# A change to a kernel

A Trainium2 kernel in raw Bass. Each change is traced through the code before it is run; then its result is given, and at the end why.

## The inputs

From the reference program:

~~~python
D_MODEL = 1024
BATCH = 1
SEQ = 256
DEPTH = 2
N_A_LAYERS = DEPTH // 2
N_B_LAYERS = DEPTH - N_A_LAYERS
CHUNK = 128
A_EXPAND = 2
A_WIDTH = A_EXPAND * D_MODEL
A_GROUPS = 16
A_GROUP_DIM = A_WIDTH // A_GROUPS
HEAD_DIM = 64
N_Q_HEADS = D_MODEL // HEAD_DIM
N_KV_HEADS = max(1, N_Q_HEADS // 8)
Q_PER_KV = N_Q_HEADS // N_KV_HEADS
B_WIDTH = N_Q_HEADS * HEAD_DIM
KV_WIDTH = N_KV_HEADS * HEAD_DIM
WINDOW = 128
ROPE_THETA = 10000.0
EPS = 1e-5
DEPTH_2 = 1
N_HEADS_NA = 8
N_HEADS_DIL = 8
D_NA = N_HEADS_NA * HEAD_DIM
D_DIL = N_HEADS_DIL * HEAD_DIM
D_MIX = D_NA + D_DIL
GRID_W = 64
NA_ROWS_MAX = 8
NA_COLS = 16
DIL_CONFIGS = ((128, 1), (512, 4), (2048, 16))
Q_BLOCK = 128
PEER_HEADS = 8
PEER_NKEYS = 128
PEER_N = PEER_NKEYS * PEER_NKEYS
PEER_DKEY = 256
PEER_TOPK = 16
PEER_TOKEN_BLOCK = 128
EPS_2 = 1e-6
_drawn_inputs = setup_inputs
def setup_inputs(seed=0):
    out = dict(first_inputs(seed))
    for name, value in second_inputs(seed + 1).items():
        if name != "x":
            out[name + "_2"] = value
    return out
def setup_inputs(seed=0):
    import zlib
    import numpy as np
    out = dict(_drawn_inputs(seed))
    spreads = {}
    factors = {'a_norm_g': 2.884,
     'a_ln_g': 7.664,
     'a_ln_b': 7.675,
     'a_bs': 3.901,
     'kv_norm_g': 5.844,
     'b_kv': 2.689,
     'b_norm_g': 5.599,
     'b_bq': 6.683,
     'b_sinks': 2.951,
     'norm1_g_2': 3.843,
     'na_rpb_2': 2.723,
     'out_norm_na_g_2': 60.495,
     'out_norm_dil_g_2': 57.524,
     'final_g_2': 22.632,
     'norm2_g_2': 15.012}
    for name, (base, spread) in spreads.items():
        noise = np.random.default_rng([zlib.crc32(name.encode()), seed]).standard_normal(out[name].shape)
        drawn = base * np.exp(spread * noise) if base else spread * noise
        out[name] = __import__('jax').numpy.asarray(drawn.astype(out[name].dtype))
    for name, factor in factors.items():
        out[name] = (out[name] * factor).astype(out[name].dtype)
    return out
~~~

## The kernel

This version passes the check below. Parts that the changes do not touch are left out, as marked.

~~~python
from contextlib import ExitStack
import numpy as np
import concourse.bass as bass
# ... lines 4 to 9 stand in the diff
ACT = mybir.ActivationFunctionType
AX_X = mybir.AxisListType.X
P = 128
T = 256
NT = T // P
D = 1024
KC = D // P
CW = KC * P
AW = 2048
AG = AW // P
HD = 64
NPAIR = 8
NMOD = 6 * D // P
NK = 128
PH = 8
TOPK = 16
NEG = -1e30
EPS_A = 1e-5
EPS_B = 1e-6
RING = 4
C_V, C_UG = 0, AG
C_AOUT = C_UG + 2 * AG
C_KV = C_AOUT + 2 * KC
C_QG = C_KV + 2
C_BOUT = C_QG + 2 * NPAIR
C_V2 = C_BOUT + KC
C_QK = C_V2 + KC
C_COUT = C_QK + 2 * NPAIR
C_WQ = C_COUT + KC
TOP = 24
EARLY = TOP + T // 8
C_U = C_WQ + 2 * PH
C_V1 = C_U + EARLY
C_UV = C_V1 + EARLY
LATE = NK - EARLY
NCHUNK = C_UV + 2 * LATE
assert C_WQ % RING == 2 and EARLY % RING == 0 and C_UV % RING == 2
V_AG, V_KG, V_BG, V_BQ, V_BK, V_N1, V_N2 = 0, 8, 16, 24, 32, 33, 41
V_ADAB, V_OG = 49, 49 + NMOD
V_FG = V_OG + 8
NVEC = V_FG + 8
V_BV = NVEC
# ... lines 52 to 57 stand in the diff
    return C_QK + 2 * m - (m < 2)
def v2_chunk(n):
    return C_V2 + n if n < 7 else C_QK + 3
VB_CHUNK = C_QG + 3
class Chain:
    def __init__(self, eng, sem):
        self.eng, self.sem, self.n = eng, sem, 0
    def mark(self, ins):
        self.n += 1
        ins.then_inc(self.sem, 1)
        return self.n
    def after(self, n):
        self.eng.wait_ge(self.sem, n)
    def __call__(self, ins):
        self.after(self.mark(ins))
def up(c, g=None, per=1):
    return c if g is None else g * per + c
def tiles(view, c, g=None, per=1, width=1):
    if g is None:
        return view[:, c:c + width]
    n = view.shape[1] // per * per
    grouped = view[:, 0:n].rearrange("p (g j) n -> p g j n", j=per)
    return grouped[:, bass.ds(g + c // per, 1), c % per:c % per + width].rearrange("p a j n -> p (a j) n")
def column(view, c, g=None, per=1):
    if g is None:
        return view[:, c:c + 1]
    n = view.shape[1] // per * per
    return view[:, 0:n].rearrange("p (g j) -> p g j", j=per)[:, bass.ds(g + c // per, 1), c % per]
def two_block_kernel(nc, stream, xT, vecs, cI, cB, rows, wsT, adaT, att_bias, skT, spill, out):
    with ExitStack() as ctx:
        def sb(name, shape, dt=F32):
            return ctx.enter_context(nc.sbuf_tensor(name, shape, dt))
        def sem(name):
            return ctx.enter_context(nc.semaphore(name))
        raw = sb("raw", [P, RING, CW])
        WH = sb("WH", [P, RING, CW], F32R)
        WL = sb("WL", [P, RING, CW], F32R)
        X1 = sb("X1", [P, 2, KC, T], F32R)
        X1H, X1L = X1[:, 0], X1[:, 1]
        idio = sb("idio", [P, 2 * P])
        ident, iota = idio[:, 0:P], idio[:, P:2 * P]
        ones = sb("ones", [P, P])
        vec = sb("vec", [P, NVEC + 1])
        small = sb("small", [P, 168])
        tmp = [sb(f"tmp{i}", [P, T]) for i in range(6)]
        base_wv = nc.sbuf_base
        wvH = sb("wvH", [P, 2, T], F32R)
        wvL = sb("wvL", [P, 2, T], F32R)
        hot_more = sb("hot_more", [P, 6 * NK])
        base = nc.sbuf_base
        A = sb("A", [P, NK, T])
        assert nc.lookup_mloc(A).addr == base and nc.lookup_mloc(wvH).addr == base_wv
        base_hot = nc.lookup_mloc(tmp[3]).addr
# ... lines 111 to 118 stand in the diff
        def at(name, kib, shape, dt=F32):
            off = int(kib * 1024)
            assert off + int(np.prod(shape[1:])) * 4 <= T * NK * 4, name
            return nc.alloc_sbuf_tensor_at(name, shape, dt, offset=base + off)
        x = at("x", 0, [P, KC, T])
        uR = at("uR", 8, [P, 2, T])
        X2H = at("X2H", 8, [P, KC, T], F32R)
        X2L = at("X2L", 16, [P, KC, T], F32R)
        XGH = at("XGH", 8, [P, KC, T + 2], F32R)
        XGL = at("XGL", 16.25, [P, KC, T + 2], F32R)
        vF = at("vF", 32, [P, KC, T + 2])
        YH = at("YH", 24, [P, AG, T], F32R)
        YL = at("YL", 40, [P, AG, T], F32R)
        ada = at("ada", 56, [P, 2, D])
        cb = at("cb", 64, [P, D])
        V = at("V", 68, [P, NT, AW])
        sq0 = at("sq0", 24, [P, KC, T])
        xg0 = at("xg0", 32, [P, KC, T])
        lng = at("lng", 84, [P, AG, P])
        lnb = at("lnb", 92, [P, AG, P])
        ws = at("ws", 100, [P, AG, P])
        bsb = at("bsb", 108, [P, AG, P])
        cBt = at("cBt", 116, [P, 8 * P])
        perm, cosT, sinT = cBt[:, 0:P], cBt[:, P:3 * P], cBt[:, 3 * P:5 * P]
        mask = cBt[:, 5 * P:8 * P]
        R = at("R", 120.5, [P, 2, T])
        nm = at("nm", 122.5, [P, T])
        nt = at("nt", 123.5, [P, T])
        vst = at("vst", 124.5, [P, NT, 8, 6])
        sinkb = at("sinkb", 125, [P, NPAIR, 4])
        minus_sink = at("minus_sink", 125.25, [P, NPAIR, 4])
        vs = at("vs", 125.75, [P, 2, T])
        sgate = at("sgate", 68, [P, NPAIR, T])
        oT = at("oT", 68, [P, NPAIR, T])
# ... lines 153 to 171 left out
        sc = at("sc", 70, [P, 2, NT, NK])
# ... lines 173 to 180 left out
        sk = at("sk", 99, [P, 2, NK])
        sc2 = at("sc2", 90, [P, NT, NK])
# ... lines 183 to 188 left out
        fgr = at("fgr", 12, [P, D])
        yo = at("yo", 16, [P, NT, D])
        unread = at("unread", 32, [P, NT, D])
        sqf = at("sqf", 24, [P, NT, D])
        modT, mod = small[:, 0:NMOD], small[:, NMOD:2 * NMOD]
        s1, s2 = small[:, 96:104], small[:, 104:112]
        rtok = small[:, 112:116]
        mx, negm, dsk = small[:, 116:120], small[:, 120:124], small[:, 124:128]
        small_es = small[:, 128:136].rearrange("p (a k) -> p a k", a=2)
        small_den = small[:, 136:144].rearrange("p (a k) -> p a k", a=2)
        small_rc = small[:, 144:152].rearrange("p (a k) -> p a k", a=2)
        mv = small[:, 152:156]
        rstd, st0, st1 = small[:, 156:158], small[:, 158:160], small[:, 160:162]
        st2, fsum = small[:, 162:163], small[:, 163:166]
        ps = ctx.enter_context(nc.psum_tensor("ps", [P, 8, 512], F32))
        gate_l, i1_l, i2_l = ps[:, 2, 0:T], ps[:, 2, T:2 * T], ps[:, 3, 0:T]
        v_second = ps[:, 4, 0:T].rearrange("p (r k) -> p r k", k=TOPK)
        i_second = ps[:, 4, T:2 * T].rearrange("p (r k) -> p r k", k=TOPK)
        place_key = ps[:, 5, 0:T].rearrange("p (r k) -> p r k", k=TOPK)
        first_u = ps[:, 6, 0:T].bitcast(U32).rearrange("p (r k) -> p r k", k=TOPK)
        second_u = ps[:, 6, T:2 * T].bitcast(U32).rearrange("p (r k) -> p r k", k=TOPK)
        raw_in = [sem(f"raw_in{i}") for i in range(RING)]
        h_done, l_done, chunk_done = sem("h_done"), sem("l_done"), sem("chunk_done")
        vec_in, c_in, a_in, b_in, sk_in = sem("vec_in"), sem("c_in"), sem("a_in"), sem("b_in"), sem("sk_in")
        x_in = [sem(f"x_in{i}") for i in range(2)]
        first_in = [sem(f"first_in{i}") for i in range(2)]
        half_high, half_low = sem("half_high"), sem("half_low")
        ada_in = [sem(f"ada_in{i}") for i in range(2)]
        bias_in = [sem(f"bias_in{i}") for i in range(2)]
        ada_used = sem("ada_used")
        dve_link, act_link = sem("dve_link"), sem("act_link")
        sum_ready, psn_ready, m_ready, root_ready, r_ready = (
            sem("sum_ready"), sem("psn_ready"), sem("m_ready"), sem("root_ready"), sem("r_ready"))
# ... lines 222 to 227 stand in the diff
        v_out, st_done = sem("v_out"), sem("st_done")
        ln_m, ln_root, xhat_ready = sem("ln_m"), sem("ln_root"), sem("xhat_ready")
        ws_ready, vs_ready, sv_mm = sem("ws_ready"), sem("vs_ready"), sem("sv_mm")
        ur_ready, th_ready = sem("ur_ready"), sem("th_ready")
        gr_ready, sg_ready, svb_ready = sem("gr_ready"), sem("sg_ready"), sem("svb_ready")
        k_ready, v_ready = sem("k_ready"), sem("v_ready")
        vt_ready, vt_mm, vf_ready, sink_ready = sem("vt_ready"), sem("vt_mm"), sem("vf_ready"), sem("sink_ready")
        shift_high, shift_low, near_ready = sem("shift_high"), sem("shift_low"), sem("near_ready")
        qb_ready, rope_mm, rope_s, rope_c, q_ready = (
            sem("qb_ready"), sem("rope_mm"), sem("rope_s"), sem("rope_c"), sem("q_ready"))
        s_mm, s_ready, mx_ready, negm_ready, dsk_ready = (
            sem("s_mm"), sem("s_ready"), sem("mx_ready"), sem("negm_ready"), sem("dsk_ready"))
        p_ready, es_ready, den_ready, rc_ready = sem("p_ready"), sem("es_ready"), sem("den_ready"), sem("rc_ready")
        pt_mm, pt_ready, o_mm, on_ready, ot_mm, ot_done = (
            sem("pt_mm"), sem("pt_ready"), sem("o_mm"), sem("on_ready"), sem("ot_mm"), sem("ot_done"))
        gate_ready = sem("gate_ready")
        qt_ready, sc_mm, sc_ready, sc_used = sem("qt_ready"), sem("sc_mm"), sem("sc_ready"), sem("sc_used")
        tr_mm, spill_done = sem("tr_mm"), sem("spill_done")
        lists_ready, lt_mm, lt_ready, exp_in, exp_ready = (
            sem("lists_ready"), sem("lt_mm"), sem("lt_ready"), sem("exp_in"), sem("exp_ready"))
        hot2_ready = [sem(f"hot2_ready{i}") for i in range(2)]
        gm_ready, prod_ready, eq_ready = sem("gm_ready"), sem("prod_ready"), sem("eq_ready")
        dist_ready, dist2_ready = sem("dist_ready"), sem("dist2_ready")
        hot_ready, gate_mm, gate_out = sem("hot_ready"), sem("gate_mm"), sem("gate_out")
        half_ready, pre_ready, gelu_ready, w_ready, wh_ready, wl_ready = (
            sem("half_ready"), sem("pre_ready"), sem("gelu_ready"), sem("w_ready"), sem("wh_ready"), sem("wl_ready"))
        z_ready, first_out = sem("z_ready"), sem("first_out")
        token_done, first_high, first_low = sem("token_done"), sem("first_high"), sem("first_low")
        fin_in, fy_ready, fsum_ready, out_ready, out_done = (
            sem("fin_in"), sem("fy_ready"), sem("fsum_ready"), sem("out_ready"), sem("out_done"))
        ada_sum, ln_r, t_ready, mxs_ready = sem("ada_sum"), sem("ln_r"), sem("t_ready"), sem("mxs_ready")
        vg_ready, mg_ready, acc_clear, diag_ready = (
            sem("vg_ready"), sem("mg_ready"), sem("acc_clear"), sem("diag_ready"))
# ... lines 261 to 264 left out
        def _(sp):
# ... lines 266 to 276 left out
            def half_tiles(i):
                pair, half = i % 4, slice(i // 4 * 512, i // 4 * 512 + 512)
                return stream[C_COUT + 2 * pair:C_COUT + 2 * pair + 2].rearrange("a p n -> p a n")[:, :, half]
# ... lines 280 to 305 left out
            for k, loads in enumerate(later):
                for j in range(RING):
                    load(RING * (k + 1) + j)
                    if j == 1:
                        for dst, src, done in loads:
                            sp.dma_start(dst, src).then_inc(done, 16)
# ... lines 312 to 344 left out
        iota4 = iota.unsqueeze(1).broadcast_to([P, 4, NK])
        def of_four(row, e, half):
            return row[:, 8 * e + 4 * half:8 * e + 4 * half + 4].unsqueeze(2).broadcast_to([P, 4, NK])
# ... lines 348 to 358 left out
        def in_place(e):
            return TOP + e
        def gate_bank(e):
            return 4 + 2 * (e % 2)
        ROUNDS = T // 8
        @block.scalar
        def _(act):
# ... lines 366 to 368 left out
            def load_ada(n, g=None):
                act.wait_ge(ada_used, up(n - 1, g, 2))
                src = adaT[n:n + 1].rearrange("a p n -> p a n") if g is None else ada_pairs[n % 2][:, bass.ds(g + n // 2, 1), :]
                act.dma_start(ada[:, n % 2:n % 2 + 1, :], src).then_inc(ada_in[n % 2], 16)
            def load_bias(m, g=None):
                act.wait_ge(s_ready, up(8 + m - 1, g, 2))
                src = att_bias[m:m + 1].rearrange("a p n -> p a n") if g is None else bias_pairs[m % 2][:, bass.ds(g + m // 2, 1), :]
                act.dma_start(bias[:, m % 2:m % 2 + 1, :], src).then_inc(bias_in[m % 2], 16)
            def hi(c, g=None):
# ... lines 378 to 381 left out
                act.activation(WH[:, slot, :], raw[:, slot, :], ACT.Copy).then_inc(h_done, 1)
# ... lines 383 to 391 left out
            for half, came, done in ((slice(0, CW // 2), first_in, half_high), (slice(CW // 2, CW), raw_in, h_done)):
                for c in range(2):
                    act.wait_ge(came[c], 16)
                    act.activation(WH[:, c, half], raw[:, c, half], ACT.Copy).then_inc(done, 1)
                act.wait_ge(vec_in, 16)
                k0 = half.start // P
                act.wait_ge(x_in[k0 // 4], 16)
                for kc in range(k0, k0 + 4):
                    act.activation(X1H[:, kc, :], x[:, kc, :], ACT.Copy,
                                   scale=vec[:, V_AG + kc:V_AG + kc + 1]).then_inc(xh_ready, 1)
# ... lines 402 to 406 left out
            def v_step(q):
                act.wait_ge(chunk_done, 2 * q + 2)
                for t in range(NT):
                    act.activation(V[:, t, q * T:(q + 1) * T], ps[:, q % 2 * 2 + t, 0:T], ACT.Copy).then_inc(v_out, 1)
# ... lines 411 to 425 left out
            def y_high(n, g=None):
                act.wait_ge(yf_ready, up(n + 1, g, 2))
                act.activation(tiles(YH, n, g, 2), tmp[4 + n % 2][:, :].unsqueeze(1), ACT.Copy).then_inc(yh_ready, 1)
# ... lines 429 to 445 left out
            def sq_gained(n, g=None):
# ... lines 447 to 450 left out
                act.activation(tmp[3][:, :].unsqueeze(1), tiles(x, n, g, 4), ACT.Square,
                               scale=column(vec[:, V_FG:V_FG + 8], n, g, 4)).then_inc(sq_ready, 1)
            def sq_tile(k, src, ready, value, n, g, per):
# ... lines 454 to 456 left out
                act.activation(tmp[4][:, :].unsqueeze(1), tiles(src, n, g, per), ACT.Square).then_inc(sq_ready, 1)
            def aout_after(n, g=None):
                for i, XH in enumerate((X1H, X2H)):
                    act.wait_ge(xg_ready, up(2 * n + i + 1, g, 4))
                    act.activation(tiles(XH, n, g, 2), tmp[2 * i + n % 2][:, :].unsqueeze(1),
                                   ACT.Copy).then_inc(xh_ready, 1)
# ... lines 463 to 481 left out
            act.activation(R[:, 1, :], ps[:, 7, T:2 * T], ACT.Copy).then_inc(spread_out, 1)
            hi(C_KV + 4)
            def exps(p, g, sinks):
# ... lines 485 to 490 left out
                for h in range(2):
                    for t in range(NT):
                        k = 2 * h + t
                        keys = (slice(0, P), slice(P, 3 * P))[t] if sinks else slice(t * T, (t + 1) * T)
                        act.activation(pr_h[:, h, keys], s_h[:, h, keys], ACT.Exp, bias=negm[:, k:k + 1], scale=-1.0,
# ... lines 496 to 498 left out
            def pt_out(p, g, blocks):
# ... lines 500 to 502 left out
                for h in range(2):
                    act.activation(pT[:, h, 0:blocks, :].rearrange("p k t -> p (k t)"), ps[:, 6 + h, 0:blocks * P],
                                   ACT.Copy).then_inc(pt_ready, 1)
            def swa_step(m, g=None):
                if m < 8:
                    hi(C_QG + 3 + 2 * m, g)
                    if g is None and m == 2:
                        act.wait_ge(vt_mm, 1)
                        act.activation(vB[:, :, :].rearrange("p t d -> p (t d)"), ps[:, 2, T:2 * T],
                                       ACT.Copy).then_inc(v_ready, 1)
# ... lines 513 to 516 left out
                if g is not None or m >= 3:
                    act.wait_ge(yf_ready, up(AG + m - 2, g, 2))
                    act.activation(tiles(YH, m - 2, g, 2), tmp[4 + (m + 1) % 2][:, :].unsqueeze(1),
                                   ACT.Copy).then_inc(yh_ready, 1)
# ... lines 521 to 541 left out
            act.activation(XGH[:, :, T:T + 2], mod[:, 0:8].unsqueeze(2).broadcast_to([P, KC, 2]), ACT.Copy)\
                .then_inc(shift_high, 1)
            def gained_high(n):
                act.wait_ge(xg_ready, 2 * KC + n + 1)
                act.activation(XGH[:, n, 0:T], tmp[n % 2][:, :], ACT.Copy).then_inc(xh_ready, 1)
# ... lines 547 to 549 left out
                act.activation(tmp[3][:, :], x[:, n, :], ACT.Square,
                               scale=vec[:, V_FG + n:V_FG + n + 1]).then_inc(sq_ready, 1)
# ... lines 552 to 561 left out
            def vf_out(n, bank):
                act.wait_ge(chunk_done, v2_chunk(n) + 1)
                act.activation(vF[:, n, :], ps[:, bank, 0:T + 2], ACT.Copy).then_inc(vf_ready, 1)
            def v_token(n, bank):
                act.wait_ge(vt_mm, n + 2)
                act.wait_ge(rtok_ready, 2)
                for t in range(NT):
                    act.activation(vC[:, t, n * P:(n + 1) * P], ps[:, bank, t * P:(t + 1) * P], ACT.Copy,
                                   scale=rtok[:, 2 + t:3 + t]).then_inc(v_out, 1)
# ... lines 571 to 595 left out
            def mix_step(m, g=None):
                if m < 8:
# ... lines 598 to 600 left out
                    act.activation(qs[:, m % 2, :], ps[:, m % 2, 0:T], ACT.Copy).then_inc(qt_ready, 1)
# ... lines 602 to 632 left out
            def norm_high(n):
                act.wait_ge(yf_ready, AG + 8 + n + 1)
                act.activation(YH[:, 1 + n, :], gained_out[n], ACT.Copy).then_inc(yh_ready, 1)
            steps(act, mix_step, 8)
            exps(15, None, False)
            for h, turned in enumerate(((pt_first, 1), (pt_mm, 16))):
# ... lines 639 to 641 left out
                act.activation(pT[:, h, 0:4, :].rearrange("p k t -> p (k t)"), ps[:, 6 + h, 0:4 * P],
                               ACT.Copy).then_inc(pt_ready, 1)
# ... lines 644 to 646 left out
            act.activation(small[:, 167:168], vec[:, 0:1], ACT.Sqrt, scale=0.0).then_inc(act_link, 1)
# ... lines 648 to 670 left out
            for i in range(2):
                link.mark(act.activation(g2b[:, i * 512:i * 512 + 512], ps[:, 2 + i, :], ACT.Copy))
            def xtok_out(i, turned):
                act.wait_ge(tr_mm, turned)
                link.mark(act.activation(xtok[:, i // 2, i % 2 * 512:i % 2 * 512 + 512], ps[:, xtok_bank(i), :], ACT.Copy))
# ... lines 676 to 687 left out
            def qt_out(n, g=None):
                act.wait_ge(chunk_done, up(C_WQ + 1 + n, g, 4))
                if g is not None or n >= 2:
                    act.wait_ge(sc_mm, up(n - 1, g, 4))
                act.activation(qt[:, n % 2, :], ps[:, n % 2, 0:T], ACT.Copy).then_inc(qt_ready, 1)
            def sc_out(n, g=None):
                act.wait_ge(sc_mm, up(n + 1, g, 4))
                if g is not None or n >= 2:
                    act.wait_ge(sc_used, up(2 * n - 2, g, 8))
                act.activation(sc[:, n % 2, :, :].rearrange("p t n -> p (t n)"), ps[:, 2 + n % 2, 0:T],
                               ACT.Copy).then_inc(sc_ready, 1)
            def wq_step(n, g=None):
                hi(C_WQ + 3 + n, g)
                qt_out(n, g)
                if g is not None or n >= 1:
                    sc_out(n - 1, g)
            for n in range(4):
                wq_step(n)
            with act.Fori(1, 4) as g:
                for n in range(4):
                    wq_step(n, g)
            def early_gelu(j, g=None):
                act.wait_ge(chunk_done, up(C_U + j + 1, g, 4))
                act.activation(tiles(A, j, g, 4), ps[:, j % 2:j % 2 + 1, 0:T], ACT.Gelu).then_inc(gelu_ready, 1)
            def early_step(j, g=None):
                hi(C_U + 3 + j, g)
                early_gelu(j, g)
                if g is None and j == 0:
                    sc_out(2 * PH - 1)
            fours(act, TOP - 8, early_step)
            act.wait_ge(exp_in, 1)
            act.activation(best[:, :, :], best[:, :, :], ACT.Exp).then_inc(exp_ready, 1)
            for j in range(TOP - 8, TOP - 1):
# ... lines 721 to 726 stand in the diff
                o = O2b[:, e % 2, :, :].rearrange("p k n -> p (k n)")
                act.wait_ge(dist_ready, e + 1)
                act.activation(o, o, ACT.Square).then_inc(dist2_ready, 1)
                act.wait_ge(dist2_ready, e + 1)
                act.activation(o, o, ACT.Relu, bias=ones[:, 0:1], scale=-1.0).then_inc(hot2_ready[1], 1)
            def gates_out(e):
# ... lines 733 to 739 stand in the diff
                ins = act.activation(ps[:, j % 2, 0:n], ps[:, j % 2, 0:n], ACT.Gelu)
                if n < T:
                    ins = act.activation(A[:, j, n:T], ps[:, j % 2, n:T], ACT.Gelu)
                ins.then_inc(gelu_ready, 1)
            hot_second(0)
            early_gelu(TOP - 1)
            for e in range(ROUNDS):
                hi(C_U + TOP + 3 + e)
                if e + 1 < ROUNDS:
                    hot_second(e + 1)
                gates_out(e)
                gelu_round(e)
                if e == 20:
                    act.wait_ge(gm_ready, ROUNDS // 2)
                    act.activation(firstH[:, :, :], A[:, 0:2, 0:P], ACT.Copy).then_inc(first_high, 1)
            act.wait_ge(gm_ready, ROUNDS)
            act.wait_ge(prod_ready, ROUNDS)
            def early_down(j, g=None):
                if g is not None or j >= 2:
                    act.wait_ge(chunk_done, up(C_V1 + j - 1, g, 4))
                act.activation(wvH[:, j % 2:j % 2 + 1, :], tiles(A, j, g, 4), ACT.Copy).then_inc(wh_ready, 1)
                if g is not None or j >= 1:
                    hi(C_V1 + 2 + j, g)
            fours(act, EARLY, early_down)
            hi(C_UV + 2)
            def gelu(i, g=None):
                act.wait_ge(chunk_done, up_done(i) if g is None else up(C_UV + 2 * i, g, 4))
                if g is not None or i >= 2:
                    act.wait_ge(wl_ready, up(EARLY + i - 1, g, 2))
                act.activation(tmp[i % 2][:, :], ps[:, i % 2, T:2 * T], ACT.Copy).then_inc(half_ready, 1)
                act.wait_ge(pre_ready, up(i + 1, g, 2))
                act.activation(tmp[i % 2][:, :], tmp[i % 2][:, :], ACT.Gelu).then_inc(gelu_ready, 1)
            def w_high(i, g=None):
                act.wait_ge(w_ready, up(i + 1, g, 2))
                if i == LATE - 1:
                    act.activation(lastH[:, :], tmp[2 + i % 2][:, :], ACT.Copy).then_inc(wh_ready, 1)
                    return
                act.wait_ge(chunk_done, down_done(i - 2) if g is None else up(C_UV + 2 * i - 1, g, 4))
                act.activation(wvH[:, i % 2, :], tmp[2 + i % 2][:, :], ACT.Copy).then_inc(wh_ready, 1)
# ... lines 779 to 802 left out
            act.activation(small[:, 167:168], vec[:, 0:1], ACT.Sqrt, scale=0.0).then_inc(act_link, 1)
            def last_square(k, src, dst):
                act.wait_ge(fy_ready, k + 1)
                act.activation(dst, src, ACT.Square, scale=D ** -0.5, accum_out=fsum[:, k:k + 1]).then_inc(fsum_ready, 1)
# ... lines 807 to 816 left out
            act.activation(yo[:, 0, :], sqf[:, 0, :], ACT.Copy, scale=rstd[:, 0:1]).then_inc(first_out, 1)
# ... lines 818 to 820 left out
        def _(dve):
            link = Chain(dve, dve_link)
            def lo(c, g=None):
# ... lines 824 to 827 left out
                dve.tensor_tensor(WL[:, slot, :], raw[:, slot, :], WH[:, slot, :].bitcast(F32),
                                  ALU.subtract).then_inc(l_done, 1)
# ... lines 830 to 851 left out
            for half, high, done in ((slice(0, CW // 2), half_high, half_low), (slice(CW // 2, CW), h_done, l_done)):
                for c in range(2):
                    dve.wait_ge(high, c + 1)
                    dve.tensor_tensor(WL[:, c, half], raw[:, c, half], WH[:, c, half].bitcast(F32),
                                      ALU.subtract).then_inc(done, 1)
                dve.wait_ge(vec_in, 16)
                k0 = half.start // P
                dve.wait_ge(x_in[k0 // 4], 16)
                for kc in range(k0, k0 + 4):
                    dve.wait_ge(xh_ready, kc + 1)
                    dve.scalar_tensor_tensor(out=X1L[:, kc, :], in0=x[:, kc, :], scalar=vec[:, V_AG + kc:V_AG + kc + 1],
                                             in1=X1H[:, kc, :].bitcast(F32), op0=ALU.mult,
                                             op1=ALU.subtract).then_inc(xl_ready, 1)
# ... lines 865 to 899 left out
            for cols in (slice(0, 2 * P), slice(2 * P, AW)):
                for t in range(NT):
                    dve.tensor_scalar(V[:, t, cols], V[:, t, cols], mv[:, 2 * t:2 * t + 1], rstd[:, t:t + 1],
                                      ALU.subtract, ALU.mult).then_inc(xhat_ready, 1)
# ... lines 904 to 906 left out
            def y_low(n, count, src, g, per):
                dve.wait_ge(yh_ready, up(count + 1, g, per))
                dve.tensor_tensor(tiles(YL, n, g, per), src, tiles(YH, n, g, per).bitcast(F32),
                                  ALU.subtract).then_inc(yl_ready, 1)
# ... lines 911 to 939 left out
            def x_low(XL, XH, n, count, src, g, per, cper):
                dve.wait_ge(xh_ready, up(count + 1, g, cper))
                dve.tensor_tensor(tiles(XL, n, g, per), src, tiles(XH, n, g, per).bitcast(F32),
                                  ALU.subtract).then_inc(xl_ready, 1)
# ... lines 944 to 1000 left out
            def soft_in(p, g, sinks, between=None):
# ... lines 1002 to 1011 left out
                dve.scalar_tensor_tensor(out=s_h[:, :, 0:n], in0=ps[:, 4:6, 0:n], scalar=-HD ** -0.5, in1=b,
                                         op0=ALU.mult, op1=ALU.subtract).then_inc(s_ready, 1)
# ... lines 1014 to 1109 left out
            dve.tensor_tensor(XGL[:, :, T:T + 2], mod[:, 0:8].unsqueeze(2).broadcast_to([P, KC, 2]),
                              XGH[:, :, T:T + 2].bitcast(F32), ALU.subtract).then_inc(shift_low, 1)
            def gained_low(n):
                dve.wait_ge(xh_ready, 3 * KC + n + 1)
                dve.tensor_tensor(XGL[:, n, 0:T], tmp[n % 2][:, :], XGH[:, n, 0:T].bitcast(F32),
                                  ALU.subtract).then_inc(xl_ready, 1)
# ... lines 1116 to 1140 left out
            def modulated(k, gains, shifts, r, after=lambda kc: None):
                def low(kc):
                    dve.wait_ge(xh_ready, (4 + k) * KC + kc + 1)
                    dve.scalar_tensor_tensor(out=X1L[:, kc, :], in0=F[:, kc, :], scalar=shifts[:, kc:kc + 1],
                                             in1=X1H[:, kc, :].bitcast(F32), op0=ALU.add,
                                             op1=ALU.subtract).then_inc(xl_ready, 1)
# ... lines 1147 to 1291 left out
            steps_ = [(a, a + 1, ROWS[a], STARTS[a]) for a in range(8)] + [(8, TOPK, 1, STARTS[8])]
            for a, b, n, at0 in steps_:
                w = n * (b - a)
                va, ia = vr[:, :, 0, a:b], ir[:, :, 0, a:b]
                vb, ib = v_second[:, :, 0:n], i_second[:, :, 0:n]
                if n > 1:
                    va, ia = va.broadcast_to([P, R16, n]), ia.broadcast_to([P, R16, n])
                elif b - a > 1:
                    vb, ib = vb.broadcast_to([P, R16, b - a]), ib.broadcast_to([P, R16, b - a])
                link.mark(dve.tensor_tensor(cand[:, :, at0:at0 + w], va, vb, ALU.add))
                link.mark(dve.scalar_tensor_tensor(out=cid[:, :, at0:at0 + w], in0=ia, scalar=float(NK), in1=ib,
                                                   op0=ALU.mult, op1=ALU.add))
            link.after(link.n)
            for r in range(1, R16, 2):
                rs = (r - 1, r)
                last = top16([cand[:, k, :] for k in rs], [sc2[:, k % 2, 0:NCAND] for k in rs],
                             [best[:, k, :] for k in rs], [pos[:, k, :] for k in rs], link)
            link.after(last)
            link(dve.tensor_copy(zsum[:, :], best[:, :, 0]))
            dve.tensor_tensor(best[:, :, :], best[:, :, :], zsum[:, :].unsqueeze(2).broadcast_to([P, R16, TOPK]),
                              ALU.subtract).then_inc(exp_in, 1)
            link.mark(dve.tensor_scalar(place_key, pos[:, :, :], float(NK * NK), None, ALU.mult))
            link(dve.scalar_tensor_tensor(out=cid[:, :, :], in0=iota[:, 0:NCAND].unsqueeze(1).broadcast_to([P, R16, NCAND]),
                                          scalar=float(NK * NK), in1=cid[:, :, :], op0=ALU.mult, op1=ALU.add))
            link(dve.tensor_tensor(below[:, :, :, :], cid[:, :, :].unsqueeze(2).broadcast_to([P, R16, TOPK, NCAND]),
                                   place_key.unsqueeze(3).broadcast_to([P, R16, TOPK, NCAND]), ALU.subtract))
            link(dve.tensor_reduce(pos[:, :, :], below[:, :, :, :].bitcast(U32), AX_X, ALU.min))
            link.mark(dve.tensor_scalar(first_u, pos[:, :, :], 7, None, ALU.logical_shift_right))
            link(dve.tensor_scalar(second_u, pos[:, :, :], NK - 1, None, ALU.bitwise_and))
            link.mark(dve.tensor_copy(i1[:, :, :], first_u))
            link(dve.tensor_copy(i2[:, :, :], second_u))
            dve.wait_ge(exp_ready, 1)
            link(dve.tensor_reduce(zsum[:, :], best[:, :, :], AX_X, ALU.add))
            link(dve.reciprocal(zsum[:, :], zsum[:, :]))
# ... lines 1326 to 1338 stand in the diff
                dve.wait_ge(gate_out, m + 1)
                dve.tensor_tensor(A[:, j, 0:n], A[:, j, 0:n], ps[:, j % 2, 0:n], ALU.mult).then_inc(prod_ready, 1)
            def hot_first(e, half):
                if e >= 1:
                    dve.wait_ge(gate_mm, 2 * e - 1 + half)
                dve.tensor_tensor(O1[:, 4 * half:4 * half + 4, :], iota4, of_four(i1_l, e, half),
                                  ALU.is_equal).then_inc(eq_ready, 1)
# ... lines 1346 to 1351 stand in the diff
                dve.tensor_tensor(O2a[:, :, :], iota4, of_four(i2_l, e, 0), ALU.is_equal).then_inc(hot2_ready[0], 1)
                hot_gated(e, 0)
                hot_first(e, 1)
                if e >= 2:
                    product_round(e - 2)
                hot_gated(e, 1)
                if e >= 1:
                    gated_round(e - 1)
                if e == 24:
                    dve.wait_ge(first_high, 1)
                    dve.tensor_tensor(firstL[:, :, :], A[:, 0:2, 0:P], firstH[:, :, :].bitcast(F32),
                                      ALU.subtract).then_inc(first_low, 1)
            gated_round(ROUNDS - 1)
            product_round(ROUNDS - 2)
            product_round(ROUNDS - 1)
            dve.wait_ge(gm_ready, ROUNDS)
            dve.wait_ge(prod_ready, ROUNDS)
            dve.wait_ge(l_done, C_V1 + 3)
            def early_down(j, g=None):
                dve.wait_ge(wh_ready, up(j + 1, g, 4))
                if g is not None or j >= 2:
                    dve.wait_ge(chunk_done, up(C_V1 + j - 1, g, 4))
                dve.tensor_tensor(wvL[:, j % 2:j % 2 + 1, :], tiles(A, j, g, 4),
                                  wvH[:, j % 2:j % 2 + 1, :].bitcast(F32), ALU.subtract).then_inc(wl_ready, 1)
                if g is not None or j >= 1:
                    lo(C_V1 + 2 + j, g)
            fours(dve, EARLY, early_down)
            lo(C_UV + 2)
            def up_sum(i, g=None):
                dve.wait_ge(half_ready, up(i + 1, g, 2))
                dve.tensor_tensor(tmp[i % 2][:, :], ps[:, i % 2, 0:T], tmp[i % 2][:, :],
                                  ALU.add).then_inc(pre_ready, 1)
            def gated(i, g=None):
                up_sum(i, g)
# ... lines 1386 to 1390 left out
            def w_low(i, g=None):
                dve.wait_ge(wh_ready, up(EARLY + i + 1, g, 2))
                if i == LATE - 1:
                    dve.tensor_tensor(lastL[:, :], tmp[2 + i % 2][:, :], lastH[:, :].bitcast(F32),
                                      ALU.subtract).then_inc(wl_ready, 1)
                    return
                dve.wait_ge(chunk_done, down_done(i - 2) if g is None else up(C_UV + 2 * i - 1, g, 4))
                dve.tensor_tensor(wvL[:, i % 2, :], tmp[2 + i % 2][:, :], wvH[:, i % 2, :].bitcast(F32),
                                  ALU.subtract).then_inc(wl_ready, 1)
# ... lines 1400 to 1453 left out
        def _(pool):
# ... lines 1455 to 1465 left out
            def v_affine(n, g=None):
                if g is not None or n >= 2:
                    pool.wait_ge(sv_mm, up(n - 1, g, 2))
                src = Vg[:, n] if g is None else \
# ... lines 1470 to 1472 left out
                pool.tensor_tensor(dst, src, tiles(lng, n, g, 2).broadcast_to([P, NT, P]), ALU.mult)\
# ... lines 1474 to 1562 left out
            def pool_low(c, g=None):
                slot = c % RING
                pool.wait_ge(h_done, up(c + 1, g, RING))
                pool.tensor_tensor(WL[:, slot, :], raw[:, slot, :], WH[:, slot, :].bitcast(F32),
                                   ALU.subtract).then_inc(l_done, 1)
# ... lines 1568 to 1571 left out
            def distance(e):
                if e >= 2:
                    pool.wait_ge(gate_mm, 2 * e - 2)
                pool.tensor_tensor(O2b[:, e % 2, :, :], iota4, of_four(tmp[2], e, 1), ALU.subtract).then_inc(dist_ready, 1)
# ... lines 1576 to 1586 left out
        def _(pe):
# ... lines 1588 to 1965 left out
            def token_sums(first, last, squares, adds):
                pe.wait_ge(sacc_done, adds)
                for i, part in enumerate((*first, last)):
                    pe.wait_ge(sq_ready, squares - len(first) + i)
                    for t in range(NT):
                        mm = pe.matmul(ps[:, 7, t:t + 1], part[:, t * P:(t + 1) * P], ones[:, 0:1], start=(i == 0 and t == 0),
                                       stop=(part is last), skip_group_check=True)
# ... lines 1973 to 2033 left out
                                       stop=(kc == KC - 1 and i == 2))
                    if kc == KC - 1:
                        mm.then_inc(chunk_done, 1)
            pe.wait_ge(act_link, 4)
            key_scores(0)
            for n in range(2, 4):
                wq_step(n)
            with pe.Fori(1, 4) as g:
                for n in range(4):
                    wq_step(n, g)
            def early_up(j, g=None):
                if g is not None or j >= 2:
                    pe.wait_ge(gelu_ready, up(j - 1, g, 4))
                else:
                    pe.wait_ge(qt_ready, 8 + 2 * PH - 1 + j)
                feature_tile(C_U + j, g, j % 2, X1H, X1L)
                if g is None and j == 0:
                    key_scores(2 * PH - 1)
            fours(pe, TOP - 4, early_up)
            for j in range(TOP - 4, TOP - 1):
                early_up(j)
            pe.wait_ge(lists_ready, 1)
            for row, src in ((gate_l, best), (i1_l, i1), (i2_l, i2)):
                for t in range(NT):
                    mm = pe.transpose(row[:, t * P:(t + 1) * P],
                                      src[:, t * PH:(t + 1) * PH, :].rearrange("p h k -> p (h k)"), ident)
            mm.then_inc(lt_mm, 1)
            early_up(TOP - 1)
            for e in range(ROUNDS):
                if e >= 2:
                    pe.wait_ge(gm_ready, e - 1)
                    pe.wait_ge(gate_out, e - 1)
                for n in range(8):
                    half, k = n // 4, n % 4
# ... lines 2068 to 2075 stand in the diff
                if e >= 2:
                    pe.wait_ge(prod_ready, e - 1)
                feature_tile(C_U + TOP + e, None, (TOP + e) % 2, X1H, X1L)
            def first_down(j):
                slot = (C_V1 + j) % RING
                pe.wait_ge(l_done, C_V1 + j + 1)
                for h in range(2):
                    hs = slice(h * 512, (h + 1) * 512)
                    for i, (a, b) in enumerate(((firstH, WH), (firstH, WL), (firstL, WH))):
                        pe.matmul(ps[:, 4 + h, :], a[:, j, :], b[:, slot, hs], start=(j == 0 and i == 0), stop=False,
                                  skip_group_check=True)
            def down(j, c, g=None, per=2, first=False, ts=range(NT)):
                pe.wait_ge(l_done, up(c + 1, g, RING))
                pe.wait_ge(wl_ready, up(j + 1, g, per))
                slot = c % RING
                for t in ts:
                    ts_ = slice(t * P, (t + 1) * P)
                    for h in range(2):
                        hs = slice(h * 512, (h + 1) * 512)
                        for i, (a, b) in enumerate(((wvH, WH), (wvH, WL), (wvL, WH))):
                            mm = pe.matmul(ps[:, 4 + 2 * t + h, :], a[:, j % 2, ts_], b[:, slot, hs],
                                           start=(first and i == 0), stop=False,
                                           skip_group_check=True)
                mm.then_inc(chunk_done, 1)
            def up_tile(i, c, g=None):
                if g is not None or i >= 2:
                    pe.wait_ge(pre_ready, up(i - 1, g, 2))
                pe.wait_ge(l_done, up(c + 1, g, RING))
                wh, wl = weight(WH, c % RING), weight(WL, c % RING)
                for kc in range(KC):
                    pe.matmul(ps[:, i % 2, :].rearrange("p (x t) -> p x t", x=2), wh(kc), X1[:, :, kc, :],
                              start=(kc == 0), stop=False, skip_group_check=True)
                    mm = pe.matmul(ps[:, i % 2, 0:T], wl(kc), X1H[:, kc, :], start=False, stop=(kc == KC - 1),
                                   skip_group_check=True)
                mm.then_inc(chunk_done, 1)
            pe.wait_ge(gm_ready, ROUNDS - 1)
            pe.wait_ge(gate_out, ROUNDS - 1)
# ... lines 2113 to 2115 left out
            pe.wait_ge(gm_ready, ROUNDS)
            pe.wait_ge(gate_out, ROUNDS)
# ... lines 2118 to 2128 left out
            down(NK - 5, NCHUNK - 8)
            for i in range(3):
                up_tile(LATE - 3 + i, NCHUNK - 7 + i)
            down(NK - 4, NCHUNK - 4)
            def last_down(j, t, h):
                c = NCHUNK - NK + j
                pe.wait_ge(l_done, c + 1)
                pe.wait_ge(wl_ready, j + 1)
                high, low = (lastH, lastL) if j == NK - 1 else (wvH[:, j % 2, :], wvL[:, j % 2, :])
                for i, (a, b) in enumerate(((high, WH), (high, WL), (low, WH))):
                    mm = pe.matmul(ps[:, 4 + 2 * t + h, :], a[:, t * P:(t + 1) * P],
                                   b[:, c % RING, h * 512:(h + 1) * 512], start=False,
                                   stop=(j == NK - 1 and i == 2), skip_group_check=True)
                return mm
            for j in range(NK - 3, NK):
# ... lines 2144 to 2146 left out
            for h in range(2):
                for j in range(NK - 3, NK):
                    mm = last_down(j, 1, h)
                mm.then_inc(token_done, 1)
def _constants():
    ident = np.eye(P, dtype=np.float32)
    iota = np.tile(np.arange(P, dtype=np.float32), (P, 1))
    half = HD // 2
    perm = np.zeros((P, P), np.float32)
    for f in range(P):
        if f % HD < half:
            perm[f + half, f] = -1.0
        else:
            perm[f - half, f] = 1.0
    inv = np.float32(10000.0) ** (-np.arange(0, HD, 2, dtype=np.float32) / np.float32(HD))
    ang = np.arange(T, dtype=np.float32)[:, None] * inv[None, :]
    f = np.arange(P) % half
# ... lines 2164 to 2185 left out
def kernel(**inputs):
# ... lines 2187 to 2204 left out
    u = a["peer_u_2"][0].reshape(NK, NK, KC, P).transpose(1, 3, 2, 0).reshape(NK, P, CW)
    v = a["peer_v_2"][0].reshape(NK, NK, D).transpose(1, 0, 2)
# ... lines 2207 to 2240 left out
~~~

## The check

Each version is built for the chip and then run in the instruction-level simulator with its race detector on. The run must end, and the outputs must be finite and agree with the reference within bounds. A version can fail by a data race, a semaphore race, a deadlock, NaN or inf, wrong values, a read of memory that it has not written, or a refusal by the build. The simulator fills memory that was never written with NaN and refuses most reads of bytes that still belong to an earlier tile.

## Change 1, to the kernel above

~~~diff
--- before.py
+++ after.py
@@ -4,6 +4,7 @@
 from concourse import mybir
 F32 = mybir.dt.float32
 F32R = mybir.dt.float32r
+F16 = mybir.dt.float16
 U32 = mybir.dt.uint32
 I32 = mybir.dt.int32
 ALU = mybir.AluOpType
@@ -52,6 +53,7 @@
 ROWS = [TOPK // (a + 1) for a in range(TOPK)]
 STARTS = [sum(ROWS[:a]) for a in range(TOPK)]
 NCAND = sum(ROWS)
+GATE_SCALE = 2.0 ** 15
 def qg_chunk(m):
     return C_QG + 2 * m - (m < 2)
 def qk_chunk(m):
@@ -111,8 +113,11 @@
         firstH, firstL = (nc.alloc_sbuf_tensor_at(name, [P, 2, P], F32R, offset=nc.lookup_mloc(t).addr)
                           for name, t in (("firstH", tmp[0]), ("firstL", tmp[1])))
         O1 = nc.alloc_sbuf_tensor_at("O1", [P, 8, NK], F32, offset=base_hot)
-        O2a = nc.alloc_sbuf_tensor_at("O2a", [P, 4, NK], F32, offset=base_hot + 8 * NK * 4)
-        O2b = nc.alloc_sbuf_tensor_at("O2b", [P, 2, 4, NK], F32, offset=base_hot + 12 * NK * 4)
+        O1h = nc.alloc_sbuf_tensor_at("O1h", [P, 8, NK, 2], F16, offset=base_hot)
+        O2a = nc.alloc_sbuf_tensor_at("O2a", [P, 4, NK], F16, offset=base_hot + 8 * NK * 4)
+        gate_w = nc.alloc_sbuf_tensor_at("gate_w", [P, T], F32, offset=base_hot + 10 * NK * 4)
+        gate_h = nc.alloc_sbuf_tensor_at("gate_h", [P, T, 2], F16, offset=base_hot + 10 * NK * 4)
+        O2b = nc.alloc_sbuf_tensor_at("O2b", [P, 2, 4, NK], F16, offset=base_hot + 12 * NK * 4)
         assert base_hot + 20 * NK * 4 <= base
         lastH, lastL = (nc.alloc_sbuf_tensor_at(name, [P, T], F32R, offset=nc.lookup_mloc(hot_more).addr + i * T * 4)
                         for i, name in enumerate(("lastH", "lastL")))
@@ -222,6 +227,7 @@
         rt_ready, rtok_ready, add_ready = sem("rt_ready"), sem("rtok_ready"), sem("add_ready")
         ones_ready, cb_ready = sem("ones_ready"), sem("cb_ready")
         pt_first, spread_out = sem("pt_first"), sem("spread_out")
+        gate_high, gate_low, gate_packed = sem("gate_high"), sem("gate_low"), sem("gate_packed")
         sq_ready, sacc_done, x_ready, xr_ready = sem("sq_ready"), sem("sacc_done"), sem("x_ready"), sem("xr_ready")
         xg_ready, xh_ready, xl_ready = sem("xg_ready"), sem("xh_ready"), sem("xl_ready")
         yf_ready, yh_ready, yl_ready = sem("yf_ready"), sem("yh_ready"), sem("yl_ready")
@@ -721,6 +727,7 @@
                 early_step(j)
             hi(C_U + 3 + TOP - 1)
             act.wait_ge(lt_mm, 1)
+            act.activation(gate_h[:, :, 1], gate_l, ACT.Copy, scale=GATE_SCALE).then_inc(gate_high, 1)
             act.activation(tmp[2][:, :], i2_l, ACT.Copy).then_inc(lt_ready, 1)
             act.wait_ge(spill_done, 32)
             def hot_second(e):
@@ -733,7 +740,7 @@
                 act.wait_ge(gate_mm, 2 * e + 2)
                 src = ps[:, gate_bank(e):gate_bank(e) + 2, :].rearrange("p b (t n) -> p (b t) n", t=4)
                 act.activation(A[:, in_place(e):NK, 8 * e:8 * e + 8].rearrange("p j t -> p t j"),
-                               src[:, :, in_place(e):NK], ACT.Copy).then_inc(gate_out, 1)
+                               src[:, :, in_place(e):NK], ACT.Copy, scale=1.0 / GATE_SCALE).then_inc(gate_out, 1)
             def gelu_round(m):
                 j, n = TOP + m, 8 * (m + 1)
                 act.wait_ge(chunk_done, C_U + j + 1)
@@ -1326,13 +1333,19 @@
             dve.tensor_tensor(best[:, :, :], best[:, :, :], zsum[:, :].unsqueeze(2).broadcast_to([P, R16, TOPK]),
                               ALU.mult).then_inc(lists_ready, 1)
             dve.wait_ge(lt_mm, 1)
+            dve.wait_ge(gate_high, 1)
+            dve.scalar_tensor_tensor(out=gate_h[:, :, 0], in0=gate_l, scalar=GATE_SCALE, in1=gate_h[:, :, 1],
+                                     op0=ALU.mult, op1=ALU.subtract).then_inc(gate_low, 1)
+            dve.wait_ge(gate_low, 1)
+            dve.tensor_copy(gate_l, gate_w[:, :]).then_inc(gate_packed, 1)
             dve.wait_ge(lt_ready, 1)
             def gated_round(e):
                 dve.wait_ge(gate_out, e + 1)
                 dve.wait_ge(gelu_ready, in_place(e))
                 gates = ps[:, gate_bank(e):gate_bank(e) + 2, :].rearrange("p b (t n) -> p (b t) n", t=4)
                 done = A[:, 0:in_place(e), 8 * e:8 * e + 8].rearrange("p j t -> p t j")
-                dve.tensor_tensor(done, done, gates[:, :, 0:in_place(e)], ALU.mult).then_inc(gm_ready, 1)
+                dve.scalar_tensor_tensor(out=done, in0=gates[:, :, 0:in_place(e)], scalar=1.0 / GATE_SCALE, in1=done,
+                                         op0=ALU.mult, op1=ALU.mult).then_inc(gm_ready, 1)
             def product_round(m):
                 j, n = TOP + m, 8 * (m + 1)
                 dve.wait_ge(gelu_ready, j + 1)
@@ -1346,6 +1359,8 @@
             def hot_gated(e, half):
                 o = O1[:, 4 * half:4 * half + 4, :]
                 dve.wait_ge(eq_ready, 2 * e + half + 1)
+                if e == 0:
+                    dve.wait_ge(gate_packed, 1)
                 dve.tensor_tensor(o, o, of_four(gate_l, e, half), ALU.mult).then_inc(hot_ready, 1)
             for e in range(ROUNDS):
                 hot_first(e, 0)
@@ -2068,8 +2083,9 @@
                     if k == 0:
                         pe.wait_ge(hot2_ready[half], e + 1)
                         pe.wait_ge(hot_ready, 2 * e + half + 1)
-                    mm = pe.matmul(ps[:, gate_bank(e) + half, k * P:(k + 1) * P], O1[:, n, :],
-                                   (O2a, O2b[:, e % 2])[half][:, k, :], start=True, stop=True)
+                    for part in (1, 0):
+                        mm = pe.matmul(ps[:, gate_bank(e) + half, k * P:(k + 1) * P], O1h[:, n, :, part],
+                                       (O2a, O2b[:, e % 2])[half][:, k, :], start=(part == 1), stop=(part == 0))
                     if k == 3:
                         mm.then_inc(gate_mm, 1)
                 pe.wait_ge(gelu_ready, TOP + e - 1)
~~~

### Trace

1. Hunks in order.
- F16 is added, and `GATE_SCALE = 2.0 ** 15`.
- Allocations: `O1h` (fp16 pairs) over `O1`. `O2a` and `O2b` become fp16. `gate_w` (fp32) and `gate_h` (fp16 pairs) share offset `10 * NK * 4`.
- Semaphores `gate_high`, `gate_low` and `gate_packed` are added.
- ScalarE: a new write of `gate_h[:, :, 1]` from `gate_l` (bank 2). `gates_out` gains scale 1/2^15.
- VectorE: writes `gate_h[:, :, 0]`, then copies `gate_w` back into `gate_l`. `gated_round` becomes a `scalar_tensor_tensor`. `hot_gated` waits for `gate_packed` at e = 0.
- TensorE: two fp16 matmuls per token replace one fp32 matmul, in banks 4 to 7.

2. Bytes, relative to `base_hot`. `O1` is 8*128*4 = 4096, so [0, 4096). `O1h` is 8*128*2*2 = 4096, the same range. `O2a` is 4*128*2 = 1024, so [4096, 5120). `gate_w` starts at 5120 and takes 1024, as does `gate_h` (256*2*2), so [5120, 6144). `O2b` starts at 6144 and takes 2*4*128*2 = 2048, so it ends at 8192. The asserted bound is 10240. Nothing overlaps except the intended aliases. `gate_w` sits in the second half of the old fp32 `O2a`.

3. Could an older user of [5120, 6144) still be active when ScalarE writes `gate_h`? Those bytes fall in `wvL` (tmp[3..5] take 3072, `wvH` 2048, then `wvL`). Formerly VectorE wrote them, as part of `O2a`, after `lt_mm` and `lt_ready`, and `lt_ready` is a ScalarE increment issued after ScalarE's own `lt_mm` wait. The new write is by ScalarE after `act.wait_ge(lt_mm, 1)`. `lt_mm` follows `pe.wait_ge(lists_ready, 1)`, and `lists_ready` comes from VectorE's last list instruction, whose inputs pass through `link(...)` waits and `dve.wait_ge(exp_ready, 1)`. The printed VectorE list work is therefore finished. The printed lines show no live reader. `wvL` itself is next written in `early_down`, after all rounds.

4. Is every byte of `gate_w` written before it is read? ScalarE writes half 1 for all 256 columns (`gate_high`). VectorE waits `gate_high` >= 1 and writes half 0 for all 256 (`gate_low`). It waits `gate_low` >= 1 and reads `gate_w`. Both halves of every word are written. The wait also matters on one engine: the Trainium skill's page on VectorE perf modes says the DRAIN does not make a same-engine read-after-write safe. Here the wait stands.

5. `gate_l` is rewritten in place. Its readers are ScalarE's copy (complete by `gate_high`) and VectorE's subtract (complete by `gate_low`); the copy comes after both. The next reader, `hot_gated(0, 0)`, waits `gate_packed` >= 1. Later calls follow that wait in VectorE's stream. Each new semaphore gets one increment, so each wait of 1 has a single source.

6. Bank 2 collisions. During ScalarE's read of `gate_l`, VectorE is held at `gate_high`. ScalarE's next instruction reads `i2_l` in bank 3 while VectorE may use bank 2. TensorE, after the transposes, runs `early_up(23)` in bank 1, then rounds in banks 4 to 7 and feature tiles in 0 and 1. ScalarE's earlier `sc_out` reads of bank 2 precede on its own queue. Nothing else touches bank 2 at this point. The VectorE write to PSUM has fp32 dtype, which is legal; the fp16 writes all land in SBUF.

7. Does the word survive the fp32 multiply in `hot_gated`? Half 1 is the upper 16 bits of the little-endian word. Gates are a normalised softmax, so they lie in [0, 1] and the scaled value is at most 32768, below the fp16 maximum of 65504. At 32768 the fp16 exponent is 30 and the mantissa 0, giving an fp32 exponent byte of 11110000 = 240. That is finite, so no word reads as NaN or inf. Multiplying by 1.0 returns the same bits, and multiplying by 0.0 gives 0, both halves zero. The sign is positive because the high part is a rounding of a non-negative value.

8. What about tiny gates? The fp32 exponent byte is zero only when the high fp16 part is below 2^-17, a gate below 2^-32. Even if such a word were flushed, the loss is negligible. If the high part is 0, the low part rounds to 0 as well. For ordinary gates the low part is at most half a unit of the high part (16 at the top), held to 11 bits, so the pair carries about 22 bits. That is close to fp32.

9. One-hots in fp16. `O2a` is 0 or 1. For `O2b`, `distance` gives integers in [-127, 127], exact in fp16. Squares reach 16129, rounded but finite, and 0 and 1 are exact. `Relu(1 - sq)` gives 1 for 0 and 0 otherwise. Slots e%2 are 1024 bytes apart. The `gate_mm` wait of 2e-2 in `distance` still covers both halves of round e-2.

10. Matmuls, e = 0, n = 0..3, bank 4. For k = 0, part 1 has start=True, then part 0 has start=False and stop=True. It adds on the bits just set in columns 0:128. k = 1 starts again and clears the bank's bits but not the data of k = 0, as the Trainium skill's PSUM page states. No group is open at that moment, and part 0 of k = 1 follows its own part 1 directly. The same holds for n = 4..7 in bank 5, for e = 1 in banks 6 and 7, and for e = 31. Both operands are fp16, stationary [128, 128] at step 2 and moving [128, 128], so no fp32 operand is mixed in.

11. `gate_mm` is still incremented once per half, on the part 0 matmul of k = 3, and matmuls complete in order. Counts remain 2 per round: `gates_out` waits 2e+2, 64 at e = 31. `hot_first` at e waits 2e-1+half, so `O1` is overwritten only after both parts of the preceding reads.

12. Scaling. Banks hold 2^15 times the gates. `gates_out` scales columns `in_place(e)` to 127 by 2^-15. `gated_round` computes (gates * 2^-15) * done for columns 0 to `in_place(e)`-1. The two cover all 128. `product_round` uses A after `gates_out`, already unscaled. The new `scalar_tensor_tensor` has one PSUM input and one SBUF input, with the shapes of the old instruction.

13. Deadlock check. ScalarE needs only `lt_mm` for `gate_high`; VectorE needs that, then its own increments. `lt_ready` follows on ScalarE without waiting on VectorE. There is no cycle. Three more semaphores on top of the 135 named stay below the 256 on the core, of which some are reserved.

14. The riskiest new access is the fp16 pair being carried through `gate_l` and the fp32 multiply. The scaled range of at most 32768 and `dve.wait_ge(gate_packed, 1)` close it. The earlier ScalarE write into `wvL`'s bytes is ordered behind `lists_ready` through `lt_mm`. No fault was found, and the remaining doubt lies in lines left out. The forecast is that the version passes.

Verdict before the run: it passes the check (chance of passing: 85 in 100).

### Result

The version read memory that it had not written, or went out of bounds.

~~~text
RuntimeError: Attempt to read data for sbuf tensor gate_w_54 (id: 29) accessed memory that's potentially conflicting with
  - gate_h_55 (line 119, 
~~~

## Trying a fix

The message refuses a read of `gate_w_54` (id 29) because its bytes conflict with `gate_h_55`, whose allocation is line 119; the rest is cut off. Change 1 allocates `gate_w` and `gate_h` as two tensors at offset `10 * NK * 4`. ScalarE writes `gate_h[:, :, 1]`, VectorE writes `gate_h[:, :, 0]`, then `dve.tensor_copy(gate_l, gate_w[:, :])` reads 1024 bytes per partition that belong to `gate_h`. Every byte is written, and the waits order the accesses, but under another tensor's name. A repair must make both dtypes views of one tensor; another semaphore would not help. `O1h` repeats the slip: `hot_first` and `hot_gated` write `O1`, and the matmul reads `O1h`. Viewing both at their allocations leaves every use unchanged.

~~~diff
--- before.py
+++ after.py
@@ -114,8 +114,8 @@
                           for name, t in (("firstH", tmp[0]), ("firstL", tmp[1])))
         O1 = nc.alloc_sbuf_tensor_at("O1", [P, 8, NK], F32, offset=base_hot)
-        O1h = nc.alloc_sbuf_tensor_at("O1h", [P, 8, NK, 2], F16, offset=base_hot)
+        O1h = O1[:, :, :].bitcast(F16).rearrange("p n (k c) -> p n k c", c=2)
         O2a = nc.alloc_sbuf_tensor_at("O2a", [P, 4, NK], F16, offset=base_hot + 8 * NK * 4)
         gate_w = nc.alloc_sbuf_tensor_at("gate_w", [P, T], F32, offset=base_hot + 10 * NK * 4)
-        gate_h = nc.alloc_sbuf_tensor_at("gate_h", [P, T, 2], F16, offset=base_hot + 10 * NK * 4)
+        gate_h = gate_w[:, :].bitcast(F16).rearrange("p (t c) -> p t c", c=2)
         O2b = nc.alloc_sbuf_tensor_at("O2b", [P, 2, 4, NK], F16, offset=base_hot + 12 * NK * 4)
         assert base_hot + 20 * NK * 4 <= base
~~~

Writes and reads of each word now name one tensor, `gate_w` or `O1`, so neither the copy nor the matmul meets a foreign owner. Sizes, offsets and semaphore counts stay as they were. The new risk is `bitcast` from 4-byte to 2-byte elements: the printed uses keep the width, and these views need the last dimension to double, from 256 to 512 and from 128 to 256. A later fault in the fp16 matmuls could also have been hidden. Passing is likelier than not. Chance of passing: 77 in 100.

The patched version passed the check.

The run confirms that the check accepts both views; the patched version was not run on a chip. The patch only quiets the check: addresses, bytes, waits and instructions are the same as before, and nothing of the change is given up. The `O1h` hunk is not proven, since no run tested it alone.

## Why change 1 failed

The rule is in the check: the simulator "refuses most reads of bytes that still belong to an earlier tile", and neither filling those bytes under another name nor ordering the accesses makes them belong to the name that reads them. Before the change `O1`, `O2a` and `O2b` were each written and read under their own names, and the gates stayed in `gate_l`, so no printed read of these lines went through a second name.

The trace in hindsight. Step 4 stopped short. It asked "Is every byte of `gate_w` written before it is read?" and answered with two writes to `gate_h`, closing on "Both halves of every word are written". That proves the bytes are filled, not that they are owned by the name that reads them. Step 2 had already put both names at [5120, 6144) and passed them as "intended aliases". Searching the diff for a write whose output is `gate_w` finds none.

Step 11 missed the second case: it follows `O1` from `hot_first` to the matmul without noting that the matmul reads through `O1h`. Step 14 then named the pair as the riskiest access, but closed it with a value range and a semaphore, neither of which bears on ownership, so its forecast of a pass was false. The patched version leaves that order and those values as they were.

Step 9's offsets and the counts in steps 2 and 11 recount correctly.

To carry over. When a change places a second `alloc_sbuf_tensor_at` name over live bytes to reinterpret their dtype, check for each name that the bytes it reads were last written under that same name; this simulator refuses most reads that fail this even when every byte is filled and ordered, while a bitcast view of one tensor passed.
